# Interleaved hi/lo layout for the second normed activation, 512-column A11/A12 products in the gate/up pair loop, reordered plain gate/up products

A Trainium2 kernel in raw Bass, reviewed for correctness before it was run.

## The reference

~~~python
import math
import jax, jax.numpy as jnp
from jax import lax
import numpy as np
D_MODEL = 1024
BATCH = 1
SEQ = 512
DEPTH = 1
HEAD_DIM = 64
N_MOBA_HEADS = 6
N_FOX_HEADS = 6
CONV_CH = 256
MOBA_W = N_MOBA_HEADS * HEAD_DIM
FOX_W = N_FOX_HEADS * HEAD_DIM
MIX_W = MOBA_W + FOX_W + CONV_CH
SPLIT_SIZES = [MOBA_W, MOBA_W, MOBA_W, FOX_W, FOX_W, FOX_W, N_FOX_HEADS, CONV_CH, CONV_CH, CONV_CH]
IN_W = int(sum(SPLIT_SIZES))
SPLIT_IDX = [int(v) for v in np.cumsum(SPLIT_SIZES)[:-1]]
MOBA_BLOCK = 256
MOBA_TOPK = 3
MOBA_Q_CHUNK = 32
FOX_Q_BLOCK = 128
CONV_WIDTH = 3
REL_BUCKETS = 32
REL_MAX_DIST = 128
D_FF = -(-8 * D_MODEL // (3 * 256)) * 256
RMS_EPS = 1e-6
kernel_name = "hybrid_moba_fox_shortconv_block"
def rms_norm(x, g):
    xf = x.astype(jnp.float32)
    y = xf * lax.rsqrt(jnp.mean(xf * xf, axis=-1, keepdims=True) + RMS_EPS)
    return (y * g.astype(jnp.float32)).astype(x.dtype)
def t5_bucket(dist):
    max_exact = REL_BUCKETS // 2
    n = jnp.maximum(dist, 0)
    nf = jnp.maximum(n, 1).astype(jnp.float32)
    large = max_exact + (jnp.log(nf / max_exact) / math.log(REL_MAX_DIST / max_exact)
                         * (REL_BUCKETS - max_exact)).astype(jnp.int32)
    large = jnp.minimum(large, REL_BUCKETS - 1)
    return jnp.where(n < max_exact, n, large)
def moba_attention(q, k, v, rel_bias):
    B, H, S, Dh = q.shape
    nb = -(-S // MOBA_BLOCK)
    pad = nb * MOBA_BLOCK - S
    kp = jnp.pad(k, ((0, 0), (0, 0), (0, pad), (0, 0)))
    vp = jnp.pad(v, ((0, 0), (0, 0), (0, pad), (0, 0)))
    kb = kp.reshape(B, H, nb, MOBA_BLOCK, Dh)
    vb = vp.reshape(B, H, nb, MOBA_BLOCK, Dh)
    kmean = jnp.mean(kb.astype(jnp.float32), axis=3)
    topk = min(MOBA_TOPK, nb)
    scale = Dh ** -0.5
    rb = rel_bias.astype(jnp.float32)
    rb_t = rb.T
    b_idx = jnp.arange(B)[:, None, None, None]
    h_idx = jnp.arange(H)[None, :, None, None]
    offs = jnp.arange(MOBA_BLOCK)
    C = MOBA_Q_CHUNK
    nC = S // C
    q_chunks = q.reshape(B, H, nC, C, Dh).transpose(2, 0, 1, 3, 4)
    def chunk(args):
        qc, c = args
        t = c * C + jnp.arange(C)
        own = (c * C) // MOBA_BLOCK
        gate = jnp.einsum('bhcd,bhnd->bhcn', qc.astype(jnp.float32), kmean)
        gate = jnp.where(jnp.arange(nb) < own, gate, -jnp.inf)
        _, sel = lax.top_k(gate, topk)
        sel_ok = jnp.arange(topk) < own
        kg = kb[b_idx, h_idx, sel]
        vg = vb[b_idx, h_idx, sel]
        kpos = sel[..., None] * MOBA_BLOCK + offs
        lg = jnp.einsum('bhcd,bhcjpd->bhcjp', qc, kg).astype(jnp.float32) * scale
        lg = lg + rb_t[h_idx[..., None], t5_bucket(t[None, None, :, None, None] - kpos)]
        lg = jnp.where(sel_ok[:, None], lg, -jnp.inf)
        ko = lax.dynamic_slice_in_dim(kp, own * MOBA_BLOCK, MOBA_BLOCK, axis=2)
        vo = lax.dynamic_slice_in_dim(vp, own * MOBA_BLOCK, MOBA_BLOCK, axis=2)
        dist = t[:, None] - (own * MOBA_BLOCK + offs)[None, :]
        lo = jnp.einsum('bhcd,bhpd->bhcp', qc, ko).astype(jnp.float32) * scale
        lo = lo + jnp.transpose(rb[t5_bucket(dist)], (2, 0, 1))
        lo = jnp.where(dist >= 0, lo, -jnp.inf)
        logits = jnp.concatenate([lo, lg.reshape(B, H, C, topk * MOBA_BLOCK)], axis=-1)
        p = jax.nn.softmax(logits, axis=-1).astype(v.dtype)
        po = p[..., :MOBA_BLOCK]
        pg = p[..., MOBA_BLOCK:].reshape(B, H, C, topk, MOBA_BLOCK)
        return (jnp.einsum('bhcp,bhpd->bhcd', po, vo)
                + jnp.einsum('bhcjp,bhcjpd->bhcd', pg, vg))
    out = lax.map(chunk, (q_chunks, jnp.arange(nC)))
    return out.transpose(1, 2, 0, 3, 4).reshape(B, H, S, Dh)
def forgetting_attention(q, k, v, log_f):
    B, H, S, Dh = q.shape
    scale = Dh ** -0.5
    cum = lax.cumsum(log_f, axis=2)
    nQ = S // FOX_Q_BLOCK
    qb = q.reshape(B, H, nQ, FOX_Q_BLOCK, Dh).transpose(2, 0, 1, 3, 4)
    cb = cum.reshape(B, H, nQ, FOX_Q_BLOCK).transpose(2, 0, 1, 3)
    kpos = jnp.arange(S)
    def blk(args):
        qi, ci, i = args
        t = i * FOX_Q_BLOCK + jnp.arange(FOX_Q_BLOCK)
        lg = (jnp.einsum('bhqd,bhsd->bhqs', qi, k).astype(jnp.float32) * scale
              + ci[..., None] - cum[:, :, None, :])
        lg = jnp.where(kpos[None, :] <= t[:, None], lg, -jnp.inf)
        p = jax.nn.softmax(lg, axis=-1).astype(v.dtype)
        return jnp.einsum('bhqs,bhsd->bhqd', p, v)
    out = lax.map(blk, (qb, cb, jnp.arange(nQ)))
    return out.transpose(1, 2, 0, 3, 4).reshape(B, H, S, Dh)
def short_conv_mixer(gate_b, gate_c, h, conv_w):
    u = gate_c * h
    y = lax.conv_general_dilated(u, conv_w[:, None, :].astype(u.dtype), window_strides=(1,),
                                 padding=[(CONV_WIDTH - 1, 0)],
                                 dimension_numbers=('NWC', 'WIO', 'NWC'),
                                 feature_group_count=CONV_CH)
    return gate_b * y
def hybrid_layer(x, w_in, b_f, conv_w, w_out, rel_bias, g_pre_mix, g_post_mix,
                 g_pre_ffn, g_post_ffn, w_gate, w_up, w_down):
    B, S, _ = x.shape
    hn = rms_norm(x, g_pre_mix)
    proj = hn @ w_in
    mq, mk, mv, fq, fk, fv, f_logit, cvb, cvc, cvh = jnp.split(proj, SPLIT_IDX, axis=-1)
    def heads(t, n):
        return t.reshape(B, S, n, HEAD_DIM).transpose(0, 2, 1, 3)
    def merge(o):
        return o.transpose(0, 2, 1, 3).reshape(B, S, -1)
    moba = moba_attention(heads(mq, N_MOBA_HEADS), heads(mk, N_MOBA_HEADS),
                          heads(mv, N_MOBA_HEADS), rel_bias)
    log_f = jax.nn.log_sigmoid((f_logit + b_f).astype(jnp.float32)).transpose(0, 2, 1)
    fox = forgetting_attention(heads(fq, N_FOX_HEADS), heads(fk, N_FOX_HEADS),
                               heads(fv, N_FOX_HEADS), log_f)
    conv = short_conv_mixer(cvb, cvc, cvh, conv_w)
    mixed = jnp.concatenate([merge(moba), merge(fox), conv], axis=-1) @ w_out
    x = x + rms_norm(mixed, g_post_mix)
    h2 = rms_norm(x, g_pre_ffn)
    ff = (jax.nn.silu(h2 @ w_gate) * (h2 @ w_up)) @ w_down
    return x + rms_norm(ff, g_post_ffn)
def setup_inputs(seed: int = 0) -> dict:
    key = jax.random.key(seed)
    ks = jax.random.split(key, 14)
    f32 = jnp.float32
    nrm = lambda k, shape, s: (jax.random.normal(k, shape, f32) * s).astype(f32)
    return {
        "x": nrm(ks[0], (BATCH, SEQ, D_MODEL), 1.0),
        "w_in": nrm(ks[1], (DEPTH, D_MODEL, IN_W), D_MODEL ** -0.5),
        "b_f": 2.0 + nrm(ks[2], (DEPTH, N_FOX_HEADS), 0.1),
        "conv_w": nrm(ks[3], (DEPTH, CONV_WIDTH, CONV_CH), CONV_WIDTH ** -0.5),
        "w_out": nrm(ks[4], (DEPTH, MIX_W, D_MODEL), MIX_W ** -0.5),
        "rel_bias": nrm(ks[5], (REL_BUCKETS, N_MOBA_HEADS), 0.5),
        "g_pre_mix": 1.0 + nrm(ks[6], (DEPTH, D_MODEL), 0.05),
        "g_post_mix": 1.0 + nrm(ks[7], (DEPTH, D_MODEL), 0.05),
        "g_pre_ffn": 1.0 + nrm(ks[8], (DEPTH, D_MODEL), 0.05),
        "g_post_ffn": 1.0 + nrm(ks[9], (DEPTH, D_MODEL), 0.05),
        "w_gate": nrm(ks[10], (DEPTH, D_MODEL, D_FF), D_MODEL ** -0.5),
        "w_up": nrm(ks[11], (DEPTH, D_MODEL, D_FF), D_MODEL ** -0.5),
        "w_down": nrm(ks[12], (DEPTH, D_FF, D_MODEL), D_FF ** -0.5),
    }
def reference(x, w_in, b_f, conv_w, w_out, rel_bias, g_pre_mix, g_post_mix,
              g_pre_ffn, g_post_ffn, w_gate, w_up, w_down):
    for l in range(DEPTH):
        x = hybrid_layer(x, w_in[l], b_f[l], conv_w[l], w_out[l], rel_bias,
                         g_pre_mix[l], g_post_mix[l], g_pre_ffn[l], g_post_ffn[l],
                         w_gate[l], w_up[l], w_down[l])
    return x
_drawn_inputs = setup_inputs
def setup_inputs(seed=0):
    import zlib
    import numpy as np
    out = dict(_drawn_inputs(seed))
    spreads = {}
    factors = {'b_f': 18.787}
    for name, (base, spread) in spreads.items():
        noise = np.random.default_rng([zlib.crc32(name.encode()), seed]).standard_normal(out[name].shape)
        drawn = base * np.exp(spread * noise) if base else spread * noise
        out[name] = __import__('jax').numpy.asarray(drawn.astype(out[name].dtype))
    for name, factor in factors.items():
        out[name] = (out[name] * factor).astype(out[name].dtype)
    return out
~~~

## The kernel before

This version passed the check below.

Parts that the change does not touch are left out, as marked.

~~~python
from contextlib import ExitStack
import concourse.bass as bass
from concourse import mybir
ALU = mybir.AluOpType
ACT = mybir.ActivationFunctionType
F32 = mybir.dt.float32
F32R = mybir.dt.float32r
BF16 = mybir.dt.bfloat16
P = 128
SEQ = 512
D = 1024
TT = SEQ // P
KT = D // P
DH = 64
N_MOBA = 6
N_FOX = 6
PAIRS = (N_MOBA + N_FOX) // 2
MOBA_PAIRS = N_MOBA // 2
CONV_CH = 256
D_FF = 2816
FT = D_FF // P
MOBA_W = N_MOBA * DH
FOX_W = N_FOX * DH
EPS = 1e-6
SCALE = DH ** -0.5
MASKED = -1.0e30
BUCKETS = 32
REL = 640
LO_COL = 32
U_WOUT = 24
U_GU = U_WOUT + KT
U_DOWN = U_GU + 2 * FT
WOUT_ORDER = [6, 0, 1, 2, 3, 4, 7, 5]
RAW = 4
DK = FT // 2
DOWN_PRODUCTS = 7
DOWN_GROUPS = ((3, 5), (5, 7), (7, 9), (9, 11), (0, 2), (2, 3))
DG = len(DOWN_GROUPS)
DOWN_SPLITS = DOWN_PRODUCTS * DG
DSLOTS = 4
A_BANK, B_BANK, C_BANK = 0, 2, 4
DOWN_CHAIN = ((A_BANK, True), (B_BANK, True), (C_BANK, True), (A_BANK, False), (C_BANK, False), (A_BANK, False),
              (A_BANK, False))
DOWN_SOURCE = (("x", "in", 1), ("y", "in", 1), ("x", "added", 1), ("x", "added", 2), ("y", "in", 2), ("y", "added", 1),
               ("x", "added", 3))
TAIL_GROUP = 2
DOWN_PARTS = (slice(0, 6), slice(6, DK))
PLAIN = 2
SP_PAIRS = FT - PLAIN
LAST_Q = SP_PAIRS - 1
HALF = SEQ // 2
HK = KT // 2
# ... lines 53 to 57 left out
SBANKS = ((0, 1, 4, 5), (2, 3, 6, 7))
PROJ = (0, 1)
SBANK = (2, 3)
TBANK = (4, 5)
OBANK = 6
VTBANK = 7
XT_BANKS = (2, 3, 4, 5, 6, 7, 2, 3)
WARM = (16, 1, 2, 0)
MIX_BANKS = (2, 0, 2, 0)
GU_BANKS = ((6, 7), (2, 3))
STEPS = 8 * PAIRS
def group(p, j):
    return j if p == 0 else 4 + 3 * (p - 1) + j
F_GROUP = 3
CONV_GROUP = group(PAIRS, 0)
GROUPS = CONV_GROUP + 6
WOUT_SLOT = ("ext0", 0, 1, 2, 3, "ext1", "ext2", "ext3")
# ... lines 75 to 104 left out
def hybrid_block(nc, x, w_in_units, w_f, b_f, conv_w, w_out, rel_bias, bucket_onehot, g_pre_mix, g_post_mix,
                 g_pre_ffn, g_post_ffn, w_gate_units, w_up_units, w_down, out):
    rel_rows = nc.dram_tensor("rel_rows", (N_MOBA, REL), F32, kind="Internal")
    cum_rows = nc.dram_tensor("cum_rows", (N_FOX, SEQ), F32, kind="Internal")
    x1_rows = nc.dram_tensor("x1_rows", (SEQ, D), F32, kind="Internal")
    with ExitStack() as ctx:
        def sem(name):
            return ctx.enter_context(nc.semaphore(name))
        base = (nc.sbuf_base + 63) // 64 * 64
        KB = 1024
        def at(name, offset, shape, dt=F32):
            return nc.alloc_sbuf_tensor_at(name, shape, dt, offset=base + offset)
        o = 0
        x_sb = at("x_sb", o, [P, TT, D])
        h2_f = [at(f"h2_f{t}", o + 4 * KB * t, [P, KT, P]) for t in range(TT)]; o += 16 * KB
        hn_hi = at("hn_hi", o, [P, KT, SEQ], F32R)
        hn_lo = at("hn_lo", o + 16 * KB, [P, KT, SEQ], F32R)
        sp_s1, sp_v6, sp_v67, sp_g2 = (at(name, o + (2 * k + 1) * KB, [P, HALF])
                                       for k, name in enumerate(("sp_s1", "sp_v6", "sp_v67", "sp_g2")))
        o += 32 * KB
        cat_hi = at("cat_hi", o, [P, KT, SEQ], F32R)
        cat_lo = at("cat_lo", o + 16 * KB, [P, KT, SEQ], F32R)
        tok_hi = at("tok_hi", o, [P, 4, HK, HALF], F32R)
        tok_f = at("tok_f", o + 16 * KB, [P, 4, HK, HALF])
        tok_lo = at("tok_lo", o + 16 * KB, [P, 4, HK, HALF], F32R)
        o += 32 * KB
        raw = [at(f"raw{n}", o + 4 * KB * n, [P, KT, P]) for n in range(RAW)]; o += 4 * KB * RAW
        w_hi = [at(f"w_hi{n}", o + 8 * KB * n, [P, KT, P], F32R) for n in range(4)]
# ... lines 133 to 211 left out
        bank = ctx.enter_context(nc.psum_tensor("bank", [P, 8, SEQ], F32))
# ... lines 213 to 300 left out
        tok_sum = sem("tok_sum")
        tok_hi_done = sem("tok_hi_done")
        tok_lo_done = sem("tok_lo_done")
        form_sum = sem("form_sum")
        form_rest_sum = sem("form_rest_sum")
        form_hi_done = sem("form_hi_done")
        form_lo_done = sem("form_lo_done")
        prod = sem("prod")
        s1_done = sem("s1_done")
        post = sem("post")
        SQ1, SQ2, SQ3, SQ4 = range(4)
        def norm_no(n, t):
            return {SQ1: t + 1, SQ2: TT + 2 * t + 1, SQ3: TT + 2 * t + 2, SQ4: 3 * TT + t + 1}[n]
        def down_block(f_half, n_half, g):
            k0, k1 = DOWN_GROUPS[g]
            return w_down[P * (DK * f_half + k0):P * (DK * f_half + k1),
                          SEQ * n_half:SEQ * (n_half + 1)].rearrange("(k p) n -> p k n", p=P)
        def down_raw(s):
            n, g = divmod(s, DG)
# ... lines 320 to 325 left out
            if n == 0:
                return act[:, 0:DK, first]
            if n == 1:
                return act[:, DK:FT, first]
            if n == 6:
                return act[:, DK:FT, second]
            return down_s[:, :, :]
        def raw_count(q):
            return 16 * ((U_GU + 2 * PLAIN + 2 * q) // RAW + 1)
        def halves_of(u):
            return raw[u][:, :, :].rearrange("p (h k) n -> p h k n", h=2)
        def split_slot(u):
            if U_WOUT <= u < U_GU:
                slot = WOUT_SLOT[u - U_WOUT]
                if isinstance(slot, int):
                    return w_hi[slot], w_lo[slot]
                return ext_hi[int(slot[3])], ext_lo[int(slot[3])]
            if U_GU <= u < U_GU + 2:
                return fst_hi[u - U_GU], fst_lo[u - U_GU]
# ... lines 345 to 347 left out
        def _(sp):
            def load(u, src, free_value=None):
                if free_value is not None:
                    sp.wait_ge(lo_done, free_value)
                sp.dma_start(raw[u % RAW][:, :, :], src).then_inc(raw_in[u % RAW], 16)
            def unit(w, n):
# ... lines 354 to 377 left out
            def load_down(which, f_half, n_half, g):
                k0, k1 = DOWN_GROUPS[g]
                dst = (down_x, down_y)[which == "y"]
                sp.dma_start(dst[:, k0:k1, :], down_block(f_half, n_half, g)).then_inc(down_in[which][g], 16)
            for g in range(DG):
                if g % 2 == 0 and g < 4:
                    sp.wait_ge(form_lo_done, 4 * (SP_PAIRS - 1 + g // 2))
                if g == 4:
                    sp.wait_ge(prod, 7 * SP_PAIRS)
                load_down("x", 0, 0, g)
            for g in range(DG):
# ... lines 389 to 525 left out
        def _(act_e):
# ... lines 527 to 551 left out
            act_e.wait_ge(consts_done, 4)
            nc.scalar.copy(wf_hl[:, :, 0:N_FOX], wf_raw[:, :, :]).then_inc(wf_hi_done, 1)
            split(3)
            def evac_hi(G):
# ... lines 556 to 582 left out
            def evac_o_top(head):
                act_e.wait_ge(pv_done, head + 1)
                if head >= 1:
                    act_e.wait_ge(o_summed, head)
                nc.scalar.copy(o_top[:, :], bank[DH:P, OBANK, :]).then_inc(o_top_done, 1)
            def evac_o(p):
                act_e.wait_ge(o_summed, 2 * p + 2)
                nc.scalar.copy(cat_hi[:, p, :], o_sum[:, :]).then_inc(o_hi, 1)
            def forget_log():
                act_e.wait_ge(f_z_done, 2)
# ... lines 593 to 600 left out
            for g in range(STEPS + 2):
# ... lines 602 to 632 left out
                if g - 8 * (PAIRS - 1) in conv_hi_at:
                    c = conv_hi_at[g - 8 * (PAIRS - 1)]
                    act_e.wait_ge(proj_read, CONV_GROUP + 3 * c + 3)
                    nc.scalar.copy(cat_hi[:, 6 + c, :], conv_o[:, :]).then_inc(conv_hi, 1)
            split(U_WOUT + 6)
            act_e.wait_ge(conv_step, 8)
            split(U_WOUT + 7)
            evac_o_top(2 * PAIRS - 1)
            evac_o(PAIRS - 1)
            act_e.wait_ge(conv_lo, 2)
            split(U_GU)
            split(U_GU + 1)
            nc.scalar.preload_act_table(ACT.Sqrt)
            def evac_h2(t):
                for b in range(2):
                    act_e.wait_ge(h2T_done, 2 * t + b + 1)
                    src = bank[:, TBANK[b], :].rearrange("p (k q) -> p k q", q=P)
                    nc.scalar.copy(hn_hi[:, 4 * b:4 * b + 4, P * t:P * (t + 1)], src).then_inc(h2_hi, 1)
                    if b == 0:
                        act_e.wait_ge(x1_out[t], 16)
                    nc.scalar.copy(h2_f[t][:, 4 * b:4 * b + 4, :], src).then_inc(h2_f_done, 1)
            for t in range(TT):
                if t == TT - 1:
                    for n in range(2):
                        act_e.wait_ge(mix_unit_used, 4 + n)
                        split(U_GU + 2 + n)
                if t >= 1:
# ... lines 660 to 666 left out
            def silu(f, par):
                act_e.wait_ge(gate_done, f + 1)
                nc.scalar.activation(silu_g[:, par, :], bank[:, GU_BANKS[par][0], :], ACT.Silu).then_inc(silu_done, 1)
            def down_hi(s):
                src, sem_in, count = down_raw(s)
# ... lines 672 to 674 left out
                k0, k1 = DOWN_GROUPS[s % DG]
                nc.scalar.copy(dw_hi[s % DSLOTS][:, 0:k1 - k0, :], src).then_inc(dw_hi_done, 1)
            def down_form_hi(n):
                if n == 1:
# ... lines 679 to 681 left out
                if n >= 2:
                    act_e.wait_ge(dw_used, DG * (n - 1))
                nc.scalar.copy(da_hi[n % 2][:, :, :], down_form(n)).then_inc(da_hi_done, 1)
            def keep(n, dst):
                b = DOWN_CHAIN[n][0]
                act_e.wait_ge(dw_used, DG * (n + 1))
                nc.scalar.copy(dst[:, :, :], bank[:, b:b + 2, :]).then_inc(kept, 1)
            def gate_hi(par, read, used):
                if used is not None:
                    act_e.wait_ge(prod, used)
                act_e.wait_ge(raw_in[2 * par], read)
                nc.scalar.copy(form_hi[par][:, A11:A12 + 1, :, :], halves_of(2 * par)).then_inc(form_hi_done, 1)
            def sum_hi(par, first, count):
                if first == S3:
                    act_e.wait_ge(form_sum, count)
                act_e.wait_ge(form_rest_sum, count - (first == S1))
                nc.scalar.copy(form_hi[par][:, first:first + 2, :, :], sum_f[:, first - S1:first - S1 + 2, :, :]
                               ).then_inc(form_hi_done, 1)
            def up_hi(par, read):
                act_e.wait_ge(raw_in[2 * par + 1], read)
                nc.scalar.copy(form_hi[par][:, A22, :, :], raw[2 * par + 1][:, HK:KT, :]).then_inc(form_hi_done, 1)
            def silu_second(q, par):
                act_e.wait_ge(post, q * 5 + (C12 + 1))
                nc.scalar.activation(silu_g[:, par, HALF:SEQ], sp_g2[:, :], ACT.Silu).then_inc(silu_done, 1)
            def keep_p1(q, par):
                act_e.wait_ge(prod, q * 7 + (P1 + 1))
                if not isinstance(q, int) or q >= 1:
                    act_e.wait_ge(post, q * 5 + (V6 + 1 - 5))
                nc.scalar.copy(sp_s1[:, :], bank[:, SBANKS[par][0], 0:HALF]).then_inc(s1_done, 1)
            def silu_first(q, par):
                act_e.wait_ge(prod, q * 7 + (P2 + 1))
                act_e.wait_ge(act_done, q + 1)
                nc.scalar.activation(silu_g[:, par, 0:HALF], bank[:, SBANKS[par][0], 0:HALF], ACT.Silu
                                     ).then_inc(silu_done, 1)
            def forms(q, par, head=True, tail=True):
                read = raw_count(q) if isinstance(q, int) else q * 8 + (raw_count(par) - 8 * par)
                if head:
                    gate_hi(par, read, None if isinstance(q, int) and q < 2 else (q - 1) * 7)
                if tail:
                    sum_hi(par, S1, q * 2 + 2)
                    sum_hi(par, S3, q * 2 + 2)
                    up_hi(par, read)
            forms(0, 0)
            act_e.wait_ge(tok_sum, 8)
            for n in (T2, T3, T1, T4):
                nc.scalar.copy(tok_hi[:, n, :, :], tok_f[:, n, :, :]).then_inc(tok_hi_done, 1)
            for f in range(PLAIN):
                silu(f, f)
            def turn(q, par):
                more = not isinstance(q, int) or q < LAST_Q
                if more:
                    if isinstance(q, int) and q == 0:
                        act_e.wait_ge(h2_lo, 2 * TT)
                        act_e.wait_ge(up_done, PLAIN)
                    forms(q + 1, 1 - par, tail=False)
                else:
                    act_e.wait_ge(prod, 7 * LAST_Q)
                if not isinstance(q, int) or q >= 1:
                    silu_second(q - 1, 1 - par)
# ... lines 741 to 743 left out
                else:
                    down_form_hi(0)
                    act_e.wait_ge(form_lo_done, 4 * SP_PAIRS)
                    down_hi(0)
                    down_hi(1)
# ... lines 749 to 756 left out
            silu_second(LAST_Q, LAST_Q % 2)
            act_e.wait_ge(prod, 7 * SP_PAIRS)
            keep_at = {DG + 4: (0, c11), 3 * DG + 4: (2, c22), 4 * DG + 4: (3, c12)}
            for s in range(2, 4 * DG):
# ... lines 761 to 799 left out
        def _(dve):
            def split(u, value=None):
                hi, lo = split_slot(u)
                dve.wait_ge(hi_done, u + 1 if value is None else value)
                nc.vector.tensor_tensor(lo[:, :, :], raw[u % RAW][:, :, :], hi[:, :, :],
                                        ALU.subtract).then_inc(lo_done, 1)
            def inverse_std(n, t):
                dve.wait_ge(std_done, norm_no(n, t))
# ... lines 808 to 818 left out
            for k in range(KT):
                dve.wait_ge(hn_hi_done, k + 1)
                nc.vector.scalar_tensor_tensor(out=hn_lo[:, k, :], in0=bank[:, XT_BANKS[k], :],
                                               scalar=g_mix_c[:, k:k + 1], in1=hn_hi[:, k, :], op0=ALU.mult,
                                               op1=ALU.subtract).then_inc(hn_lo_done, 1)
                if k == KT // 2 - 1:
                    split(0)
# ... lines 826 to 828 left out
            nc.vector.tensor_tensor(wf_hl[:, :, LO_COL:LO_COL + N_FOX], wf_raw[:, :, :], wf_hl[:, :, 0:N_FOX],
                                    ALU.subtract).then_inc(wf_lo_done, 1)
            split(3)
            def conv_tail(G):
# ... lines 833 to 890 left out
            def forget_cum():
                dve.wait_ge(f_log_done, 2)
                nc.vector.scalar_tensor_tensor(out=f_z[:, :], in0=f_z[:, :], scalar=0.0, in1=f_log[:, :],
                                               op0=ALU.min, op1=ALU.subtract).then_inc(f_z_done, 1)
                dve.wait_ge(f_z_done, 3)
                dve.wait_ge(consts_done, 5)
                nc.vector.tensor_tensor_scan(f_cum[:, :], f_one[:, :], f_z[:, :], 0.0, ALU.mult,
                                             ALU.subtract).then_inc(f_cum_done, 1)
            def evac_v(p):
                dve.wait_ge(v_hi_done, p + 1)
                nc.vector.tensor_tensor(v_hl[p % 2][:, :, :, DH:P],
                                        bank[:, VTBANK, :].rearrange("p (j h d) -> p j h d", j=TT, h=2),
                                        v_hl[p % 2][:, :, :, 0:DH], ALU.subtract).then_inc(v_lo_done, 1)
            def evac_pT(g):
                i = query_tile(g)
                dve.wait_ge(pT_hi_done, g + 1)
                nc.vector.tensor_tensor(pT_lo[:, 0:i + 1, P * i:P * (i + 1)],
                                        bank[:, TBANK[g % 2], 0:P * (i + 1)].rearrange("p (j q) -> p j q", q=P),
                                        pT_hi[:, 0:i + 1, P * i:P * (i + 1)], ALU.subtract).then_inc(pT_lo_done, 1)
            def sum_o(head):
                p, h = divmod(head, 2)
# ... lines 912 to 914 left out
                nc.vector.tensor_tensor(o_sum[DH * h:DH * (h + 1), :], bank[0:DH, OBANK, :], o_top[:, :],
                                        ALU.add).then_inc(o_summed, 1)
            def evac_o(p):
                dve.wait_ge(o_hi, p + 1)
# ... lines 919 to 979 left out
            sum_o(2 * PAIRS - 1)
            split(U_WOUT + 7)
            evac_o(PAIRS - 1)
            dve.wait_ge(conv_lo, 2)
            split(U_GU)
            split(U_GU + 1)
            def evac_h2(t):
                for b in range(2):
                    dve.wait_ge(h2_f_done, 2 * t + b + 1)
                    nc.vector.tensor_tensor(hn_lo[:, 4 * b:4 * b + 4, P * t:P * (t + 1)],
                                            h2_f[t][:, 4 * b:4 * b + 4, :],
                                            hn_hi[:, 4 * b:4 * b + 4, P * t:P * (t + 1)], ALU.subtract
                                            ).then_inc(h2_lo, 1)
            def token_sum(m):
                cols = slice(0, P)
                b11, b21 = h2_f[0][:, 0:HK, :], h2_f[0][:, HK:KT, :]
                b12, b22 = h2_f[2][:, 0:HK, :], h2_f[2][:, HK:KT, :]
                to, in0, in1, needs = ((T1, b12, b11, 0), (T3, b22, b12, 0), (T2, b22, tok_f[:, T1, :, cols], 1),
                                       (T4, b21, tok_f[:, T2, :, cols], 3))[m]
                if m == 0:
                    dve.wait_ge(h2_f_done, 6)
                    dve.wait_ge(mix_done, TT)
                if needs:
                    dve.wait_ge(tok_sum, needs)
                nc.vector.tensor_tensor(tok_f[:, to, :, cols], in0, in1, ALU.subtract).then_inc(tok_sum, 1)
            for t in range(TT):
                if t == TT - 1:
# ... lines 1007 to 1023 left out
                dve.wait_ge(mix_normed, t + 1)
                nc.vector.tensor_tensor(x_sb[:, t, :], x_sb[:, t, :], y, ALU.add).then_inc(x1_done, 1)
                if t == TT - 1:
                    token_sum(2)
# ... lines 1028 to 1035 left out
            def gated(f):
                dve.wait_ge(silu_done, f + 1)
                dve.wait_ge(up_done, f + 1)
                nc.vector.tensor_tensor(act[:, f, :], bank[:, GU_BANKS[f][1], :], silu_g[:, f, :], ALU.mult
                                        ).then_inc(act_done, 1)
            def form_rest(q, par, part):
                dve.wait_ge(form_hi_done, q * 4 + (part + 1))
                if part == H1:
                    src, sl = halves_of(2 * par), slice(A11, A12 + 1)
# ... lines 1045 to 1055 left out
            def fourth_sum(q, par):
                dve.wait_ge(raw_in[2 * par], raw_count(q) if isinstance(q, int) else
                            q * 8 + (raw_count(par) - 8 * par))
                dve.wait_ge(form_rest_sum, q * 2 + 1)
                nc.vector.tensor_tensor(sum_f[:, 3, :, :], raw[2 * par][:, HK:KT, :], sum_f[:, 1, :, :], ALU.subtract
                                        ).then_inc(form_rest_sum, 1)
            def gate_second(q, par):
                dve.wait_ge(prod, q * 7 + (P3 + 1))
                dve.wait_ge(post, q * 5 + (V6 + 1))
                if not isinstance(q, int) or q >= 1:
                    dve.wait_ge(silu_done, q * 2 + PLAIN)
                nc.vector.tensor_tensor(sp_g2[:, :], bank[:, SBANKS[par][3], 0:HALF], sp_v6[:, :], ALU.add
                                        ).then_inc(post, 1)
            def product_of(q, par):
                dve.wait_ge(post, q * 5 + (C21 + 1))
                dve.wait_ge(silu_done, q * 2 + (PLAIN + 2))
                dst = act[:, q + PLAIN, :] if isinstance(q, int) else \
                    act[:, bass.ds(q + PLAIN, 1), :].rearrange("p o n -> p (o n)")
                nc.vector.tensor_tensor(dst, up_sb[:, par, :], silu_g[:, par, :], ALU.mult).then_inc(act_done, 1)
            def sum_v6(q, par):
                dve.wait_ge(s1_done, q + 1)
                dve.wait_ge(prod, q * 7 + (P6 + 1))
                nc.vector.tensor_tensor(sp_v6[:, :], bank[:, SBANKS[par][1], 0:HALF], sp_s1[:, :], ALU.add
                                        ).then_inc(post, 1)
            def sum_v67(q, par):
                dve.wait_ge(prod, q * 7 + (P7 + 1))
                dve.wait_ge(post, q * 5 + (V6 + 1))
                nc.vector.tensor_tensor(sp_v67[:, :], bank[:, SBANKS[par][2], 0:HALF], sp_v6[:, :], ALU.add
                                        ).then_inc(post, 1)
            def up_second(q, par):
                dve.wait_ge(prod, q * 7 + (P5 + 1))
                dve.wait_ge(post, q * 5 + (V67 + 1))
                nc.vector.tensor_tensor(up_sb[:, par, HALF:SEQ], bank[:, SBANKS[par][3], 0:HALF], sp_v67[:, :],
                                        ALU.add).then_inc(post, 1)
            def up_first(q, par):
                dve.wait_ge(prod, q * 7 + (P4 + 1))
                nc.vector.tensor_tensor(up_sb[:, par, 0:HALF], bank[:, SBANKS[par][2], 0:HALF], sp_v6[:, :],
                                        ALU.add).then_inc(post, 1)
            def down_lo(s):
                k0, k1 = DOWN_GROUPS[s % DG]
                src, _, _ = down_raw(s)
                dve.wait_ge(dw_hi_done, s + 1)
                nc.vector.tensor_tensor(dw_lo[s % DSLOTS][:, 0:k1 - k0, :], src, dw_hi[s % DSLOTS][:, 0:k1 - k0, :],
                                        ALU.subtract).then_inc(dw_lo_done, 1)
            def down_form_lo(n, part):
                k = DOWN_PARTS[part]
                dve.wait_ge(da_hi_done, n + 1)
                nc.vector.tensor_tensor(da_lo[n % 2][:, k, :], down_form(n)[:, k, :], da_hi[n % 2][:, k, :],
                                        ALU.subtract).then_inc(da_lo_done, 1)
            def down_sums(n, part):
                k = DOWN_PARTS[part]
                a11, a12 = act[:, 0:DK, 0:HALF], act[:, DK:FT, 0:HALF]
# ... lines 1108 to 1136 left out
            def turn(q, par):
                more = not isinstance(q, int) or q < LAST_Q
                before = not isinstance(q, int) or q >= 1
                if before:
                    gate_second(q - 1, 1 - par)
                if more:
                    second_sum(q + 1, 1 - par)
                    form_rest(q + 1, 1 - par, H1)
                    fourth_sum(q + 1, 1 - par)
                if before:
                    product_of(q - 1, 1 - par)
                sum_v6(q, par)
                if more:
                    form_rest(q + 1, 1 - par, H3A)
                else:
                    down_form_lo(0, 0)
                sum_v67(q, par)
                if more:
                    form_rest(q + 1, 1 - par, H3B)
                else:
                    down_form_lo(0, 1)
                up_second(q, par)
                if more:
                    form_rest(q + 1, 1 - par, H2)
                else:
                    down_lo(0)
                up_first(q, par)
                if not more:
                    down_lo(1)
            for q in range(2):
                turn(q, q)
            with dve.Fori(1, SP_PAIRS // 2 - 1) as i:
                for par in range(2):
                    turn(i * 2 + par, par)
            for q in (LAST_Q - 1, LAST_Q):
                turn(q, q % 2)
# ... lines 1173 to 1212 left out
            for t in range(2):
# ... lines 1214 to 1218 left out
                for h, c in ((1, c22), (0, c21)):
                    nc.vector.scalar_tensor_tensor(out=c[:, t, :], in0=c[:, t, :], scalar=rstd[:, SQ4, 2 + t:3 + t],
                                                   in1=x1_sb[:, 2 + t, SEQ * h:SEQ * (h + 1)], op0=ALU.mult,
                                                   op1=ALU.add).then_inc(y_done, 1)
        @block.tensor
        def _(pe):
            def product(out_ap, st, mv, first, last):
                (sh, sl), (mh, ml) = st, mv
                nc.tensor.matmul(out_ap, sh, mh, start=first, stop=False)
# ... lines 1228 to 1233 left out
            def relative_rows():
# ... lines 1235 to 1237 left out
                nc.tensor.matmul(bank[0:N_MOBA, PROJ[1], 0:REL - SEQ], relb[:, :], onehot[:, SEQ:REL], start=True,
                                 stop=True).then_inc(rel_done, 1)
            for t in range(TT):
                warm(t, WARM[t])
# ... lines 1242 to 1249 left out
            def proj_step(G, u, k):
                if k == 0:
                    pe.wait_ge(lo_done, u + 1)
                    if G >= 2:
                        pe.wait_ge(proj_read, G - 1)
# ... lines 1255 to 1257 left out
                if k == KT - 1:
                    mm.then_inc(proj_done, 1)
            def pass_of(j, ks, weight, part, first=False, last=False):
                for k in ks:
                    mm = nc.tensor.matmul(bank[:, PROJ[j], :], weight[j][:, k, :], part[:, k, :],
# ... lines 1263 to 1282 left out
            pass_of(1, early, w_hi, hn_lo)
            pe.wait_ge(lo_done, 1)
            pass_of(0, early, w_lo, hn_hi)
            for k in late:
# ... lines 1287 to 1294 left out
            pass_of(1, late, w_hi, hn_lo)
            pe.wait_ge(lo_done, 2)
            pass_of(1, range(KT), w_lo, hn_hi, last=True).then_inc(proj_done, 1)
            for k in range(KT):
                proj_step(group(0, 2), 2, k)
# ... lines 1300 to 1352 left out
            def mix_part(t, n):
                k = WOUT_ORDER[n]
                if t == 0:
                    pe.wait_ge(lo_done, U_WOUT + n + 1)
                    if k < PAIRS:
                        pe.wait_ge(o_lo, k + 1)
# ... lines 1359 to 1381 left out
                        if g >= 2:
                            transpose_step(g - 2)
                if s == 1:
                    v_tokens(p)
            pe.wait_ge(biased, STEPS)
            for n in range(KT):
                mix_part(0, n)
                if n < 2:
                    transpose_step(STEPS - 2 + n)
                if n == 4:
                    pv(2 * PAIRS - 1)
            def h2_tokens(t):
                pe.wait_ge(h2_done, t + 1)
                for b in range(2):
                    if t >= 1:
                        pe.wait_ge(h2_lo, 2 * t - 1 + b)
                    else:
                        pe.wait_ge(pT_lo_done, STEPS)
                    for k in range(4 * b, 4 * b + 4):
# ... lines 1401 to 1403 left out
            for t in range(1, TT):
                if t == 1:
                    pe.wait_ge(proj_read, GROUPS)
                else:
                    pe.wait_ge(mix_normed, t - 1)
                for n in range(KT):
                    mix_part(t, n)
                    if n == (5 if t == TT - 1 else 6):
                        h2_tokens(t - 1)
            def ff_half(slot, b, tokens):
                for k in range(KT):
                    mm = product(bank[:, b, tokens], (slot[0][:, k, :], slot[1][:, k, :]),
                                 (hn_hi[:, k, tokens], hn_lo[:, k, tokens]), k == 0, k == KT - 1)
                return mm
            pe.wait_ge(lo_done, U_GU + 2)
            pe.wait_ge(h2_lo, 2 * (TT - 1))
            pe.wait_ge(o_lo, PAIRS)
            pe.wait_ge(v_lo_done, PAIRS)
            early, late, every = slice(0, SEQ - P), slice(SEQ - P, SEQ), slice(0, SEQ)
            g0, u0 = split_slot(U_GU), split_slot(U_GU + 1)
            g1, u1 = split_slot(U_GU + 2), split_slot(U_GU + 3)
            ff_half(g0, GU_BANKS[0][0], early)
            ff_half(u0, GU_BANKS[0][1], early)
            h2_tokens(TT - 1)
            pe.wait_ge(mix_normed, 3)
            pe.wait_ge(lo_done, U_GU + 3)
            ff_half(g1, GU_BANKS[1][0], early)
            pe.wait_ge(h2_lo, 2 * TT)
            ff_half(g0, GU_BANKS[0][0], late).then_inc(gate_done, 1)
            ff_half(u0, GU_BANKS[0][1], late).then_inc(up_done, 1)
            ff_half(g1, GU_BANKS[1][0], late).then_inc(gate_done, 1)
            pe.wait_ge(lo_done, U_GU + 4)
            ff_half(u1, GU_BANKS[1][1], every).then_inc(up_done, 1)
            def block_product(bank_no, par, form, mv, first):
                for k in range(HK):
                    st = form_hi[par][:, form, k, :], form_lo[par][:, form, k, :]
                    (sh, sl), (mh, ml) = st, mv(k)
                    out_ap = bank[:, bank_no, 0:HALF]
                    nc.tensor.matmul(out_ap, sh, mh, start=first and k == 0, stop=False, skip_group_check=True)
                    nc.tensor.matmul(out_ap, sh, ml, start=False, stop=False, skip_group_check=True)
                    mm = nc.tensor.matmul(out_ap, sl, mh, start=False, stop=k == HK - 1, skip_group_check=True)
                mm.then_inc(prod, 1)
            def direct(k0, c0):
                return lambda k: (hn_hi[:, k0 + k, c0:c0 + HALF], hn_lo[:, k0 + k, c0:c0 + HALF])
            def tokens(n):
                return lambda k: (tok_hi[:, n, k, :], tok_lo[:, n, k, :])
            def pair(q, par):
                first_pair = isinstance(q, int) and q == 0
                a_bank, b_bank, c_bank, d_bank = (SBANKS[par][n] for n in (0, 1, 3, 2))
                pe.wait_ge(form_lo_done, q * 4 + (H1 + 1))
                if not first_pair:
                    pe.wait_ge(silu_done, q * 2 + (PLAIN - 3))
                    if isinstance(q, int) and q == 1:
                        pe.wait_ge(act_done, PLAIN)
                    else:
                        pe.wait_ge(post, q * 5 - 5)
                block_product(a_bank, par, A11, direct(0, 0), True)
                pe.wait_ge(form_lo_done, q * 4 + (H3B + 1))
                if first_pair:
                    pe.wait_ge(tok_lo_done, 1)
                block_product(b_bank, par, S2, tokens(T2), True)
                if first_pair:
                    pe.wait_ge(tok_lo_done, 2)
                block_product(d_bank, par, S3, tokens(T3), True)
                if first_pair:
                    pe.wait_ge(tok_lo_done, 3)
                block_product(c_bank, par, S1, tokens(T1), True)
                pe.wait_ge(s1_done, q + 1)
                block_product(a_bank, par, A12, direct(HK, 0), False)
                pe.wait_ge(form_lo_done, q * 4 + (H2 + 1))
                if first_pair:
                    pe.wait_ge(tok_lo_done, 4)
                pe.wait_ge(post, q * 5 + (V67 + 1))
                block_product(d_bank, par, A22, tokens(T4), False)
                pe.wait_ge(post, q * 5 + (C22 + 1))
                block_product(c_bank, par, S4, direct(HK, HALF), False)
            for q in range(2):
                pair(q, q)
            with pe.Fori(1, SP_PAIRS // 2) as i:
                for par in range(2):
                    pair(i * 2 + par, par)
            def down_mm(n, k, slot, j, t, first, last):
                b = DOWN_CHAIN[n][0]
                (sh, sl), (mh, ml) = (da_hi[n % 2], da_lo[n % 2]), (dw_hi[slot], dw_lo[slot])
                tokens_of = slice(P * t, P * (t + 1))
# ... lines 1489 to 1493 left out
                return nc.tensor.matmul(out_ap, sl[:, k, tokens_of], mh[:, j, :], start=False, stop=last,
                                        skip_group_check=True)
            def down_group(n, g, ts):
                s = DG * n + g
                k0, k1 = DOWN_GROUPS[g]
                for k in range(k0, k1):
                    for t in ts:
                        mm = down_mm(n, k, s % DSLOTS, k - k0, t, g == 0 and k == k0, g == DG - 1 and k == k1 - 1)
                return mm
            pe.wait_ge(silu_done, 2 * LAST_Q + PLAIN - 1)
            pe.wait_ge(post, 5 * LAST_Q)
            for n in range(DOWN_PRODUCTS - 1):
                pe.wait_ge(da_lo_done, 2 * (n + 1))
                if n == 1:
                    pe.wait_ge(silu_done, 2 * LAST_Q + PLAIN + 1)
                    pe.wait_ge(post, 5 * SP_PAIRS)
                if 3 <= n <= 5:
                    pe.wait_ge(kept, n - 2)
                for g in range(DG if n < 5 else DG - 2):
                    pe.wait_ge(dw_lo_done, DG * n + g + 1)
                    down_group(n, g, range(2)).then_inc(dw_used, 1)
            pe.wait_ge(dw_lo_done, DG * 6)
            for g in (DG - 2, DG - 1):
                mm = down_group(5, g, (0,))
# ... lines 1518 to 1544 left out
def kernel(x, w_in, b_f, conv_w, w_out, rel_bias, g_pre_mix, g_post_mix, g_pre_ffn, g_post_ffn, w_gate, w_up,
# ... lines 1546 to 1579 left out
    for name, a in arrays.items():
        a = np.ascontiguousarray(a)
        ins[f"in_{name}"] = a
        args.append(nc.dram_tensor(f"in_{name}", a.shape, mybir.dt.from_np(a.dtype), kind="ExternalInput").ap())
    out = nc.dram_tensor("out", (SEQ, D), F32, kind="ExternalOutput").ap()
# ... lines 1585 to 1588 left out
~~~

## The change

The high and low parts of the post-mix normed activation now lie side by side for each 256-token half. One 512-column matmul can therefore stream both against the high weight form, and only the low weight form needs a second, narrow matmul. The two PSUM halves of the A bank are summed off the tensor engine: ScalarE copies the upper half to SBUF and VectorE adds the lower half, once after A11 and once after A12. Three semaphores (`p1_done`, `c11_kept`, `c11_done`) order this. The plain gate/up products move to 256-token halves, and the transposes of the last token tile and the last PV step are placed differently to fill tensor-engine waits.

~~~diff
--- before.py
+++ after.py
@@ -116,12 +116,14 @@
             return nc.alloc_sbuf_tensor_at(name, shape, dt, offset=base + offset)
         o = 0
         x_sb = at("x_sb", o, [P, TT, D])
         h2_f = [at(f"h2_f{t}", o + 4 * KB * t, [P, KT, P]) for t in range(TT)]; o += 16 * KB
-        hn_hi = at("hn_hi", o, [P, KT, SEQ], F32R)
-        hn_lo = at("hn_lo", o + 16 * KB, [P, KT, SEQ], F32R)
-        sp_s1, sp_v6, sp_v67, sp_g2 = (at(name, o + (2 * k + 1) * KB, [P, HALF])
-                                       for k, name in enumerate(("sp_s1", "sp_v6", "sp_v67", "sp_g2")))
+        hn = at("hn", o, [P, 2 * KT * SEQ], F32R)
+        hn_hi, hn_lo = (hn[:, KT * SEQ * n:KT * SEQ * (n + 1)].rearrange("p (k n) -> p k n", k=KT) for n in range(2))
+        h2_hl = hn[:, :].rearrange("p (k h two n) -> p k h two n", k=KT, h=2, two=2)
+        sp_s1, sp_v6, sp_v67, sp_g2, sp_c11 = (at(name, o + (4 * (n // 2) + 2 + n % 2) * KB, [P, HALF])
+                                               for n, name in enumerate(("sp_s1", "sp_v6", "sp_v67", "sp_g2",
+                                                                         "sp_c11")))
         o += 32 * KB
         cat_hi = at("cat_hi", o, [P, KT, SEQ], F32R)
         cat_lo = at("cat_lo", o + 16 * KB, [P, KT, SEQ], F32R)
         tok_hi = at("tok_hi", o, [P, 4, HK, HALF], F32R)
@@ -306,8 +308,11 @@
         form_hi_done = sem("form_hi_done")
         form_lo_done = sem("form_lo_done")
         prod = sem("prod")
         s1_done = sem("s1_done")
+        p1_done = sem("p1_done")
+        c11_kept = sem("c11_kept")
+        c11_done = sem("c11_done")
         post = sem("post")
         SQ1, SQ2, SQ3, SQ4 = range(4)
         def norm_no(n, t):
             return {SQ1: t + 1, SQ2: TT + 2 * t + 1, SQ3: TT + 2 * t + 2, SQ4: 3 * TT + t + 1}[n]
@@ -331,8 +336,10 @@
                 return act[:, DK:FT, second]
             return down_s[:, :, :]
         def raw_count(q):
             return 16 * ((U_GU + 2 * PLAIN + 2 * q) // RAW + 1)
+        def h2_part(t, b, part):
+            return h2_hl[:, 4 * b:4 * b + 4, t // 2, part, P * (t % 2):P * (t % 2 + 1)]
         def halves_of(u):
             return raw[u][:, :, :].rearrange("p (h k) n -> p h k n", h=2)
         def split_slot(u):
             if U_WOUT <= u < U_GU:
@@ -646,9 +653,9 @@
             def evac_h2(t):
                 for b in range(2):
                     act_e.wait_ge(h2T_done, 2 * t + b + 1)
                     src = bank[:, TBANK[b], :].rearrange("p (k q) -> p k q", q=P)
-                    nc.scalar.copy(hn_hi[:, 4 * b:4 * b + 4, P * t:P * (t + 1)], src).then_inc(h2_hi, 1)
+                    nc.scalar.copy(h2_part(t, b, 0), src).then_inc(h2_hi, 1)
                     if b == 0:
                         act_e.wait_ge(x1_out[t], 16)
                     nc.scalar.copy(h2_f[t][:, 4 * b:4 * b + 4, :], src).then_inc(h2_f_done, 1)
             for t in range(TT):
@@ -706,14 +713,17 @@
             def keep_p1(q, par):
                 act_e.wait_ge(prod, q * 7 + (P1 + 1))
                 if not isinstance(q, int) or q >= 1:
                     act_e.wait_ge(post, q * 5 + (V6 + 1 - 5))
-                nc.scalar.copy(sp_s1[:, :], bank[:, SBANKS[par][0], 0:HALF]).then_inc(s1_done, 1)
+                nc.scalar.copy(sp_s1[:, :], bank[:, SBANKS[par][0], HALF:SEQ]).then_inc(s1_done, 1)
             def silu_first(q, par):
                 act_e.wait_ge(prod, q * 7 + (P2 + 1))
+                if not isinstance(q, int) or q >= 1:
+                    act_e.wait_ge(silu_done, q * 2 + (PLAIN - 1))
+                nc.scalar.copy(sp_c11[:, :], bank[:, SBANKS[par][0], HALF:SEQ]).then_inc(c11_kept, 1)
+                act_e.wait_ge(c11_done, q + 1)
                 act_e.wait_ge(act_done, q + 1)
-                nc.scalar.activation(silu_g[:, par, 0:HALF], bank[:, SBANKS[par][0], 0:HALF], ACT.Silu
-                                     ).then_inc(silu_done, 1)
+                nc.scalar.activation(silu_g[:, par, 0:HALF], sp_c11[:, :], ACT.Silu).then_inc(silu_done, 1)
             def forms(q, par, head=True, tail=True):
                 read = raw_count(q) if isinstance(q, int) else q * 8 + (raw_count(par) - 8 * par)
                 if head:
                     gate_hi(par, read, None if isinstance(q, int) and q < 2 else (q - 1) * 7)
@@ -985,12 +995,10 @@
             split(U_GU + 1)
             def evac_h2(t):
                 for b in range(2):
                     dve.wait_ge(h2_f_done, 2 * t + b + 1)
-                    nc.vector.tensor_tensor(hn_lo[:, 4 * b:4 * b + 4, P * t:P * (t + 1)],
-                                            h2_f[t][:, 4 * b:4 * b + 4, :],
-                                            hn_hi[:, 4 * b:4 * b + 4, P * t:P * (t + 1)], ALU.subtract
-                                            ).then_inc(h2_lo, 1)
+                    nc.vector.tensor_tensor(h2_part(t, b, 1), h2_f[t][:, 4 * b:4 * b + 4, :], h2_part(t, b, 0),
+                                            ALU.subtract).then_inc(h2_lo, 1)
             def token_sum(m):
                 cols = slice(0, P)
                 b11, b21 = h2_f[0][:, 0:HK, :], h2_f[0][:, HK:KT, :]
                 b12, b22 = h2_f[2][:, 0:HK, :], h2_f[2][:, HK:KT, :]
@@ -1071,10 +1079,18 @@
                 dve.wait_ge(silu_done, q * 2 + (PLAIN + 2))
                 dst = act[:, q + PLAIN, :] if isinstance(q, int) else \
                     act[:, bass.ds(q + PLAIN, 1), :].rearrange("p o n -> p (o n)")
                 nc.vector.tensor_tensor(dst, up_sb[:, par, :], silu_g[:, par, :], ALU.mult).then_inc(act_done, 1)
+            def sum_p1(q, par):
+                dve.wait_ge(s1_done, q + 1)
+                nc.vector.tensor_tensor(sp_s1[:, :], bank[:, SBANKS[par][0], 0:HALF], sp_s1[:, :], ALU.add
+                                        ).then_inc(p1_done, 1)
+            def sum_c11(q, par):
+                dve.wait_ge(c11_kept, q + 1)
+                nc.vector.tensor_tensor(sp_c11[:, :], bank[:, SBANKS[par][0], 0:HALF], sp_c11[:, :], ALU.add
+                                        ).then_inc(c11_done, 1)
             def sum_v6(q, par):
-                dve.wait_ge(s1_done, q + 1)
+                dve.wait_ge(p1_done, q + 1)
                 dve.wait_ge(prod, q * 7 + (P6 + 1))
                 nc.vector.tensor_tensor(sp_v6[:, :], bank[:, SBANKS[par][1], 0:HALF], sp_s1[:, :], ALU.add
                                         ).then_inc(post, 1)
             def sum_v67(q, par):
@@ -1144,8 +1160,9 @@
                     form_rest(q + 1, 1 - par, H1)
                     fourth_sum(q + 1, 1 - par)
                 if before:
                     product_of(q - 1, 1 - par)
+                sum_p1(q, par)
                 sum_v6(q, par)
                 if more:
                     form_rest(q + 1, 1 - par, H3A)
                 else:
@@ -1159,8 +1176,9 @@
                 if more:
                     form_rest(q + 1, 1 - par, H2)
                 else:
                     down_lo(0)
+                sum_c11(q, par)
                 up_first(q, par)
                 if not more:
                     down_lo(1)
             for q in range(2):
@@ -1387,9 +1405,9 @@
             for n in range(KT):
                 mix_part(0, n)
                 if n < 2:
                     transpose_step(STEPS - 2 + n)
-                if n == 4:
+                if n == 3:
                     pv(2 * PAIRS - 1)
             def h2_tokens(t):
                 pe.wait_ge(h2_done, t + 1)
                 for b in range(2):
@@ -1409,32 +1427,33 @@
                 for n in range(KT):
                     mix_part(t, n)
                     if n == (5 if t == TT - 1 else 6):
                         h2_tokens(t - 1)
-            def ff_half(slot, b, tokens):
+            def ff_half(slot, b, half):
                 for k in range(KT):
-                    mm = product(bank[:, b, tokens], (slot[0][:, k, :], slot[1][:, k, :]),
-                                 (hn_hi[:, k, tokens], hn_lo[:, k, tokens]), k == 0, k == KT - 1)
+                    mm = product(bank[:, b, HALF * half:HALF * (half + 1)], (slot[0][:, k, :], slot[1][:, k, :]),
+                                 (h2_hl[:, k, half, 0, :], h2_hl[:, k, half, 1, :]), k == 0, k == KT - 1)
                 return mm
             pe.wait_ge(lo_done, U_GU + 2)
             pe.wait_ge(h2_lo, 2 * (TT - 1))
             pe.wait_ge(o_lo, PAIRS)
             pe.wait_ge(v_lo_done, PAIRS)
-            early, late, every = slice(0, SEQ - P), slice(SEQ - P, SEQ), slice(0, SEQ)
+            first, second = 0, 1
             g0, u0 = split_slot(U_GU), split_slot(U_GU + 1)
             g1, u1 = split_slot(U_GU + 2), split_slot(U_GU + 3)
-            ff_half(g0, GU_BANKS[0][0], early)
-            ff_half(u0, GU_BANKS[0][1], early)
-            h2_tokens(TT - 1)
+            ff_half(g0, GU_BANKS[0][0], first)
+            ff_half(u0, GU_BANKS[0][1], first)
             pe.wait_ge(mix_normed, 3)
             pe.wait_ge(lo_done, U_GU + 3)
-            ff_half(g1, GU_BANKS[1][0], early)
+            ff_half(g1, GU_BANKS[1][0], first)
+            h2_tokens(TT - 1)
+            pe.wait_ge(lo_done, U_GU + 4)
+            ff_half(u1, GU_BANKS[1][1], first)
             pe.wait_ge(h2_lo, 2 * TT)
-            ff_half(g0, GU_BANKS[0][0], late).then_inc(gate_done, 1)
-            ff_half(u0, GU_BANKS[0][1], late).then_inc(up_done, 1)
-            ff_half(g1, GU_BANKS[1][0], late).then_inc(gate_done, 1)
-            pe.wait_ge(lo_done, U_GU + 4)
-            ff_half(u1, GU_BANKS[1][1], every).then_inc(up_done, 1)
+            ff_half(g0, GU_BANKS[0][0], second).then_inc(gate_done, 1)
+            ff_half(u0, GU_BANKS[0][1], second).then_inc(up_done, 1)
+            ff_half(g1, GU_BANKS[1][0], second).then_inc(gate_done, 1)
+            ff_half(u1, GU_BANKS[1][1], second).then_inc(up_done, 1)
             def block_product(bank_no, par, form, mv, first):
                 for k in range(HK):
                     st = form_hi[par][:, form, k, :], form_lo[par][:, form, k, :]
                     (sh, sl), (mh, ml) = st, mv(k)
@@ -1442,23 +1461,33 @@
                     nc.tensor.matmul(out_ap, sh, mh, start=first and k == 0, stop=False, skip_group_check=True)
                     nc.tensor.matmul(out_ap, sh, ml, start=False, stop=False, skip_group_check=True)
                     mm = nc.tensor.matmul(out_ap, sl, mh, start=False, stop=k == HK - 1, skip_group_check=True)
                 mm.then_inc(prod, 1)
-            def direct(k0, c0):
-                return lambda k: (hn_hi[:, k0 + k, c0:c0 + HALF], hn_lo[:, k0 + k, c0:c0 + HALF])
+            def wide_product(bank_no, par, form, k0, first):
+                for k in range(HK):
+                    nc.tensor.matmul(bank[:, bank_no, :], form_hi[par][:, form, k, :],
+                                     h2_hl[:, k0 + k, 0, :, :].rearrange("p two n -> p (two n)"),
+                                     start=first and k == 0, stop=False, skip_group_check=True)
+                    mm = nc.tensor.matmul(bank[:, bank_no, 0:HALF], form_lo[par][:, form, k, :],
+                                          h2_hl[:, k0 + k, 0, 0, :], start=False, stop=k == HK - 1,
+                                          skip_group_check=True)
+                mm.then_inc(prod, 1)
+            def direct(k0, half):
+                return lambda k: (h2_hl[:, k0 + k, half, 0, :], h2_hl[:, k0 + k, half, 1, :])
             def tokens(n):
                 return lambda k: (tok_hi[:, n, k, :], tok_lo[:, n, k, :])
             def pair(q, par):
                 first_pair = isinstance(q, int) and q == 0
                 a_bank, b_bank, c_bank, d_bank = (SBANKS[par][n] for n in (0, 1, 3, 2))
                 pe.wait_ge(form_lo_done, q * 4 + (H1 + 1))
                 if not first_pair:
-                    pe.wait_ge(silu_done, q * 2 + (PLAIN - 3))
+                    if not isinstance(q, int):
+                        pe.wait_ge(c11_done, q - 1)
                     if isinstance(q, int) and q == 1:
                         pe.wait_ge(act_done, PLAIN)
                     else:
                         pe.wait_ge(post, q * 5 - 5)
-                block_product(a_bank, par, A11, direct(0, 0), True)
+                wide_product(a_bank, par, A11, 0, True)
                 pe.wait_ge(form_lo_done, q * 4 + (H3B + 1))
                 if first_pair:
                     pe.wait_ge(tok_lo_done, 1)
                 block_product(b_bank, par, S2, tokens(T2), True)
@@ -1467,17 +1496,17 @@
                 block_product(d_bank, par, S3, tokens(T3), True)
                 if first_pair:
                     pe.wait_ge(tok_lo_done, 3)
                 block_product(c_bank, par, S1, tokens(T1), True)
-                pe.wait_ge(s1_done, q + 1)
-                block_product(a_bank, par, A12, direct(HK, 0), False)
+                pe.wait_ge(p1_done, q + 1)
+                wide_product(a_bank, par, A12, HK, False)
                 pe.wait_ge(form_lo_done, q * 4 + (H2 + 1))
                 if first_pair:
                     pe.wait_ge(tok_lo_done, 4)
                 pe.wait_ge(post, q * 5 + (V67 + 1))
                 block_product(d_bank, par, A22, tokens(T4), False)
                 pe.wait_ge(post, q * 5 + (C22 + 1))
-                block_product(c_bank, par, S4, direct(HK, HALF), False)
+                block_product(c_bank, par, S4, direct(HK, 1), False)
             for q in range(2):
                 pair(q, q)
             with pe.Fori(1, SP_PAIRS // 2) as i:
                 for par in range(2):
@@ -1499,14 +1528,14 @@
                 for k in range(k0, k1):
                     for t in ts:
                         mm = down_mm(n, k, s % DSLOTS, k - k0, t, g == 0 and k == k0, g == DG - 1 and k == k1 - 1)
                 return mm
-            pe.wait_ge(silu_done, 2 * LAST_Q + PLAIN - 1)
+            pe.wait_ge(c11_done, LAST_Q)
             pe.wait_ge(post, 5 * LAST_Q)
             for n in range(DOWN_PRODUCTS - 1):
                 pe.wait_ge(da_lo_done, 2 * (n + 1))
                 if n == 1:
-                    pe.wait_ge(silu_done, 2 * LAST_Q + PLAIN + 1)
+                    pe.wait_ge(c11_done, SP_PAIRS)
                     pe.wait_ge(post, 5 * SP_PAIRS)
                 if 3 <= n <= 5:
                     pe.wait_ge(kept, n - 2)
                 for g in range(DG if n < 5 else DG - 2):
~~~

## The check

The check is the build for the chip, then a run in the instruction-level simulator with its race detector on. The run must end, and the outputs must be finite and agree with the reference within bounds. The ways it can end:

A. it passes
B. a data race: two accesses to the same memory (SBUF, PSUM or DRAM) that nothing orders, a PSUM bank conflict among them
C. a semaphore race: a wait that different increments can meet, or an increment or clear that is not ordered with a wait and can change what the wait sees
D. deadlock or hang: instructions wait on each other for ever, whether the build finds the cycle, the simulator stops, or the run times out
E. NaN or inf turns up in an output or on the way
F. wrong values: finite, but they differ from the reference by more than the check allows
G. a read of memory that was never written or still holds another tile's data, or an access out of bounds
H. the build refuses the kernel: no space, an operand or instruction that the hardware rules do not allow, or a check of the builder such as low-precision accumulation
I. the chip stops the program with an error

## The review, before the run

**Layout.** `hn` holds 8192 words. `h2_hl` gives each k 4 KB: half 0 hi, half 0 lo, half 1 hi, half 1 lo. `h2_part` maps t=0,1 to half 0 and t=2,3 to half 1, matching `direct(0/HK, ·)`. The `sp_*` offsets come to 2, 3, 6, 7 and 10 KB, which is half 1 of k=0, 1 and 2. The pair loop reads half 1 only for k=4..7, so they do not meet. The plain products do read those bytes, but they precede `prod` 1 on PE, and every `sp_*` write follows a `prod` wait.

**Reuse of hn by h2.** Hi parts of k≥4 now land in the old `hn_lo` bytes, and lo parts of k<4 in the old `hn_hi` bytes. The projections precede `h2_tokens` on PE, and ACT waits `h2T_done`. DVE waits `h2_f_done`. Safe.

**A bank.** Its lifecycle is as follows.
- P1 is written, then `keep_p1` reads the upper half (`s1_done`).
- `sum_p1` reads the lower half (`p1_done`).
- PE waits `p1_done, q + 1` before A12.
- The ACT copy waits P2 and raises `c11_kept`; `sum_c11` follows and raises `c11_done`.
- Pair q+2 waits `c11_done, q - 1`, which for that pair is q+1.

ACT and DVE never read the bank together. Pair 1 takes banks 2 and 3 from the plain products; `act_done >= PLAIN` covers both their silu and gated reads.

**Written bits.** The first wide matmul starts all 512 columns. The narrow one and A12 accumulate. The upper half never receives `stop=True`. The Trainium skill's PSUM page says the last flag has no effect, and `skip_group_check=True` is set. The sum is sh·mh + sl·mh below and sh·ml above, the same three terms as before.

**SBUF scratch.**
- `sp_s1`: `keep_p1(q)` waits for `sum_v6(q-1)` through `post`, and `sum_v6` waits `p1_done`.
- `sp_c11`: the copy waits `silu_done >= 2q+1`. With two plain silus and two per pair, that is exactly `silu_first(q-1)`.

**Deadlock, turn q.**
- ACT runs gate_hi, silu_second(q-1), keep_p1, then the form copies, then silu_first.
- DVE reaches `sum_p1` after `product_of(q-1)`, whose silus are already issued.
- DVE reaches `sum_c11` after H2, whose `up_hi` precedes `silu_first` on ACT.
- P2 needs only `p1_done` and forms from turn q-1.
- In the last turn `down_lo(0)` needs `down_hi(0)`, which appears ahead of `silu_first`.

No cycle.

**Removed silu waits on PE.** Down n=0 uses banks 0 and 1: `c11_done >= 19` and `post >= 95` release pair 18. For n=1, 20 and 100 release pair 19. Ordering against the silus still follows through `da_lo_done`, because `product_of(18)` precedes `down_form_lo(0, ·)`.

**Plain products.** Banks 2 and 3 wait `mix_normed` 3. `lo_done` U_GU+3 is now awaited before `h2_tokens(3)`; ACT splits that unit at the head of t=3, and DVE appears to mirror it in lines not shown. U_GU+4 is awaited after the transposes are issued. `gate_done` and `up_done` still reach 2. The earlier `pv` needs nothing from mix parts 4 to 7.

**Shapes.** Output and moving operand are both 512 words, one full bank. The new `first, second` locals are shadowed only by parameters in the visible code.

**Least trust.** `sp_c11` occupies bytes 10 to 11 KB of the hn region, which the old scratch (up to 8 KB) left alone. If a down-stage DMA buffer lies there behind only `prod >= 7 * SP_PAIRS`, the last `silu_first` read is unordered with it: P3(19) waits for `up_second`, not `sum_c11`. ACT and DVE writers would be ordered through `act_done`. The visible `down_x` loads fit the tok tail plus raw, so they look clear. `down_y` cannot be placed from the lines shown.

A 76%, B 11%, C 1%, D 4%, E 1%, F 3%, G 1%, H 3%, I 0%.
Forecast: A.

## The result

The version passed the check. It also gave the right result on a Trainium2 chip.

## Which parts matter

Each of these was run through the same check:

- the change without its part at lines 650 to 992 (from `nc.scalar.copy(hn_hi[:, 4 * b:4 * b + 4, P * t:P * (t + 1)], src).then`) of the kernel before: failed with a data race ("RaceCondition: Single-core race (core 0) / WRITE(hn_54) without proper synchronization with prior op READ(hn_54) which is PE instruction #1279, but this WRITE is only synchronized with PE instructions through #1273. / Prior Instruction I-4478 :  PE Matmult out=[dt.float32@bank_set+1536:[[4096, 128], [1, 256]]] in=[dt.float32r@hn_54_set+256:[[8192, 128], [1, 256]], dt.float32r@w_hi3_72_set:[[1024, 128], [1, 128]]] start_tensor_calc=False stop_tensor_calc=False tile_size=(128, 128) tile_position=(0, 0) ")
- the change without its part at lines 1391 to 1436 (from `if n == 4:`) of the kernel before: failed with a data race ("RaceCondition: Single-core race (core 0) / WRITE(hn_54) without proper synchronization with prior op READ(hn_54) which is PE instruction #1259, but this WRITE is only synchronized with PE instructions through #1249. / Prior Instruction I-4478 :  PE Matmult out=[dt.float32@bank_set+1024:[[4096, 128], [1, 384]]] in=[dt.float32r@hn_54_set+512:[[8192, 128], [1, 384]], dt.float32r@w_lo2_75_set+128:[[1024, 128], [1, 128]]] start_tensor_calc=False stop_tensor_calc=False tile_size=(128, 128) tile_position=(0, 0) ")

## Why

Nothing failed, so the question is what keeps the risky places in order.

**Layout and moved transposes.** Both left-out runs failed in this area. `h2_tokens(TT - 1)` now stands before `ff_half(u1, GU_BANKS[1][1], first)`. PE waits for `h2_lo, 2 * TT` only after that product, so u1's first half may run while tile 3 is being evacuated. No semaphore separates the two; different addresses do.

In words of `hn`, u1 reads k·1024 + [0, 512). Through `h2_part`, tile 3 writes k·1024 + [640, 768) for hi and k·1024 + [896, 1024) for lo. These never meet, but only if writers and readers use the same layout.

- **Old writers, new readers: a race.** The named read is `hn_54_set+256` over 256 words into `bank_set+1536`. That is bank 3, so u1, k=0, lo. The message does not name the writer. By count it is ScalarE's tile-3 hi copy: in the old layout it covers words [384, 512) of k=0, and tile 2 is covered by `h2_lo, 2 * (TT - 1)`.
- **New writers, old readers: a race.** The named read covers words [512, 896) into bank 2, so g1's early product, which the old order places after the transposes. By count, tile 3's new hi copy writes [640, 768).

**A bank.** Four steps protect it.

- `keep_p1` reads the upper half and raises `s1_done`.
- `sum_p1` waits for that, reads the lower half and raises `p1_done`.
- PE waits `p1_done, q + 1` before A12 adds to the bank.
- After A12, `c11_kept` orders ScalarE's copy before `sum_c11`.

Among the pairs, the next user of the bank is pair q+2. Its `c11_done, q - 1` equals q+1 in the older pair's count. Waiting on `s1_done` instead would let A12 write the lower half while `sum_p1` reads it (not run).

**Accumulation.** The wide matmul carries `start=first and k == 0` over all 512 columns; the narrow one always has `start=False`. The Trainium skill's page on PSUM says a starting matmul clears the written-bits of the whole bank in the quadrants it writes, here all four. A start on the narrow matmul would therefore make the next wide one overwrite the upper half's partial sum (not run). Lower plus upper gives sh·mh + sl·mh + sh·ml, the same three terms as before.

**Scratch.** `sp_s1` to `sp_c11` start at 2, 3, 6, 7 and 10 KB, which is half 1 of k = 0, 1, 2. Inside the pair loop, half 1 is read only through `direct(HK, 1)`, for k = 4 to 7. The plain products do read those bytes, but every scratch write follows a `prod` wait, and `prod` comes later in PE order.

The copy into `sp_c11` waits `silu_done` ≥ 2q+1. Two plain silus and two per earlier pair make that the end of `silu_first(q-1)`.

**Entry to the down stage.** The Silu in `silu_first` no longer reads PSUM, and the one in `silu_second` did not before, so `c11_done` (whose `sum_c11` waited for the PSUM copy through `c11_kept`) and `post` guard the banks. 19 and 95 release pair 18 (banks 0, 1, 4, 5); 20 and 100 release pair 19 (banks 2, 3, 6, 7).

**Not settled.** No run isolates `p1_done`, `c11_kept`, `c11_done`, the scratch offsets or the earlier `pv`. The line range of the first left-out part also spans the edits to `keep_p1` and `silu_first`, and the second part also undid the `pv` move, but both races are on `hn`, so they say nothing about those. The bytes used by later down buffers are not in the printed lines; only the pass speaks for them.

## On a chip

The chip run also gave the right result, so the mid-group reads of the A bank and the missing stop on its upper half did no harm in that run. The skill's PSUM page says a bank collision raises an error and can return wrong data. Ordering by semaphore, not one run's timing, is what rules it out, and how often the chip was run is not shown.

## The review in hindsight

The forecast of A was right. The deciding step was following the A bank through both sums with numbers: `p1_done, q + 1` before A12, and `c11_done, q - 1` matched to the pair two earlier. The written-bits step, "The first wide matmul starts all 512 columns", closed the main numeric risk.

There is one real gap. The review checked `h2_part` against `direct` and checked the semaphore counts of the plain products. It did not say that u1's first half is now issued after `h2_tokens(TT - 1)` and before the wait on `h2_lo, 2 * TT`, so it can overlap tile 3's evacuation. Only disjoint bytes make that safe, and both left-out runs failed on a read between those two points. Comparing k·1024 + [0, 512) with tile 3's two write ranges would have closed it from the printed code.

The place given least trust, `sp_c11` against later down-stage buffers, was a fair doubt given the lines shown. The pass showed no race there.

## What to carry to other kernels

When a change re-lays a shared buffer, list every writer and reader, and work out the word ranges of those that may overlap in time. In both left-out runs one side kept the old layout, and a read that matching layouts keep disjoint from tile 3's writes became a race. When a PSUM bank is filled by matmuls of different widths, check that in each accumulation the start flag sits on the first matmul issued there and on no later one, and that this matmul covers all partitions later added to, because that flag clears the bits of the whole bank in the quadrants the matmul writes.
